# A change to a kernel

A Trainium2 kernel in raw Bass. Each change is traced through the code before it is run; then its result is given, and at the end why.

## The inputs

From the reference program:

~~~python
D_MODEL = 1024
BATCH = 1
SEQ = 512
DEPTH = 2
DEC_BATCH = 8
DEC_SEQ = 1
PAST_LEN = 256
PAGE_SIZE = 128
N_HEADS = 16
HEAD_DIM = D_MODEL // N_HEADS
N_KV = 4
HPG = N_HEADS // N_KV
N_BRANCH = 3
CMP_BLOCK = 32
CMP_HIDDEN = HEAD_DIM
SEL_BLOCK = 64
TOP_N = 16
WINDOW = 512
N_BUCKETS = 32
MAX_EXACT = N_BUCKETS // 2
MAX_DISTANCE = 1024
CONV_W = 3
D_FF = 256 * ((8 * D_MODEL // 3 + 255) // 256)
N_A = DEPTH // 2
N_B = DEPTH - N_A
Q_BLOCK = 32
EPS = 1e-6
kernel_name = 'yoco_shortconv_nsa_decoder_step'
_drawn_inputs = setup_inputs
def setup_inputs(seed: int = 0) -> dict:
    key = jax.random.key(seed)
    ks = iter(jax.random.split(key, 40))
    D = D_MODEL
    def nrm(shape, scale):
        return jax.random.normal(next(ks), shape, jnp.float32) * scale
    n_pages = PAST_LEN // PAGE_SIZE
    n_used = DEC_BATCH * n_pages
    n_pool = n_used + n_used // 4
    win_buf = min(WINDOW, PAST_LEN)
    return {
        'x_prompt': nrm((BATCH, SEQ, D), 1.0),
        'x_sample': nrm((DEC_BATCH, DEC_SEQ, D), 1.0),
        'c_prompt': nrm((BATCH, D), 1.0),
        'c_sample': nrm((DEC_BATCH, D), 1.0),
        'cache_kv': nrm((n_pool, PAGE_SIZE, 4, N_KV, HEAD_DIM), 1.0),
        'cache_win': nrm((DEC_BATCH, win_buf, 2, N_KV, HEAD_DIM), 1.0),
        'state_conv_a': nrm((N_A, DEC_BATCH, CONV_W - 1, D), 1.0),
        'state_ffn_conv': nrm((DEPTH, DEC_BATCH, CONV_W - 1, 2 * D_FF), 1.0),
        'page_table': jax.random.permutation(next(ks), n_pool)[:n_used].reshape(DEC_BATCH, n_pages).astype(jnp.int32),
        'mod_w': nrm((DEPTH, 2, D, 3 * D), 0.5 * D ** -0.5),
        'mod_b': nrm((DEPTH, 2, 3 * D), 0.01),
        'norm_g': 1.0 + nrm((DEPTH, 4, D), 0.05),
        'a_w_in': nrm((N_A, D, 3 * D), D ** -0.5),
        'a_conv_w': nrm((N_A, CONV_W, D), CONV_W ** -0.5),
        'a_conv_b': nrm((N_A, D), 0.01),
        'a_w_out': nrm((N_A, D, D), D ** -0.5),
        'kv_mod_w': nrm((D, 2 * D), 0.5 * D ** -0.5),
        'kv_mod_b': nrm((2 * D,), 0.01),
        'kv_norm_g': 1.0 + nrm((D,), 0.05),
        'w_kv': nrm((D, 6 * N_KV * HEAD_DIM), D ** -0.5),
        'cmp_pe': nrm((2, CMP_BLOCK, HEAD_DIM), 0.1),
        'cmp_w1': nrm((2, CMP_BLOCK * HEAD_DIM, CMP_HIDDEN), (CMP_BLOCK * HEAD_DIM) ** -0.5),
        'cmp_w2': nrm((2, CMP_HIDDEN, HEAD_DIM), CMP_HIDDEN ** -0.5),
        'b_w_qg': nrm((N_B, D, N_HEADS * HEAD_DIM + N_BRANCH * N_HEADS), D ** -0.5),
        'b_w_out': nrm((N_B, N_HEADS * HEAD_DIM, D), (N_HEADS * HEAD_DIM) ** -0.5),
        'rel_bias': nrm((N_BUCKETS, N_HEADS), 0.5),
        'ffn_w_up': nrm((DEPTH, D, 2 * D_FF), D ** -0.5),
        'ffn_conv_w': nrm((DEPTH, CONV_W, 2 * D_FF), CONV_W ** -0.5),
        'ffn_conv_b': nrm((DEPTH, 2 * D_FF), 0.01),
        'ffn_w_down': nrm((DEPTH, D_FF, D), D_FF ** -0.5),
    }
def setup_inputs(seed=0):
    import zlib
    import numpy as np
    out = dict(_drawn_inputs(seed))
    spreads = {}
    factors = {'a_conv_b': 8.0, 'kv_mod_b': 4.819, 'ffn_conv_b': 8.0}
    for name, (base, spread) in spreads.items():
        noise = np.random.default_rng([zlib.crc32(name.encode()), seed]).standard_normal(out[name].shape)
        drawn = base * np.exp(spread * noise) if base else spread * noise
        out[name] = jnp.asarray(drawn.astype(out[name].dtype))
    for name, factor in factors.items():
        out[name] = (out[name] * factor).astype(out[name].dtype)
    return out
~~~

## The kernel

This version passes the check below. Parts that the changes do not touch are left out, as marked.

~~~python
import math
from contextlib import ExitStack
import numpy as np
import concourse.bass as bass
from concourse import mybir
D = 1024
NP = 512
NS = 8
NT = NP + NS
HALF = NT // 2
KT = D // 128
FF = 2816
FT = FF // 128
FH = FT // 2
NC9 = NS + 1
# ... lines 16 to 27 left out
UNITS = [("mix_in", 24), ("mix_out", 8), ("up00", 22), ("down00", 8), ("up01", 22), ("down01", 8),
         ("kv", 12), ("q", 8), ("attn_out", 8), ("up10", 22), ("down10", 8), ("up11", 22), ("down11", 8)]
UBASE, _n = {}, 0
for _name, _c in UNITS:
    UBASE[_name] = _n
# ... lines 33 to 39 left out
MOD_AT = {k: [m[0] for m in MODS].index(k) for k in range(5)}
# ... lines 41 to 53 left out
def constants():
    ident = np.eye(128, dtype=np.float32)
# ... lines 56 to 77 left out
def decoder_step(nc, A, O):
# ... lines 79 to 85 left out
    with ctx:
# ... lines 87 to 99 left out
        h_hi, h_at = place("h_hi", (128, KT, NT), f32r)
# ... lines 101 to 107 left out
        ident = keep("ident", 128, 128)
# ... lines 109 to 118 left out
        up10 = keep("up10", 128, 10, 2 * FT)
# ... lines 120 to 125 left out
        rt = keep("rt", 128, 5)
        r1 = keep("r1", 128, 5)
        rr = keep("rr", 128, 5)
        sw = keep("sw", 128, 5)
        rs2s = keep("rs2s", 128, NS)
# ... lines 131 to 139 left out
        hfs = [hf[0], hf[1], sq]
# ... lines 141 to 163 left out
        gqt = [put(f"gqt{s}", 128, NT) for s in range(2)]
# ... lines 165 to 269 left out
        pu = [ctx.enter_context(nc.psum_tensor(f"pu{s}", [128, 1024], f32)) for s in range(2)]
        pn = ctx.enter_context(nc.psum_tensor("pn", [128, 1024], f32))
        pm = [ctx.enter_context(nc.psum_tensor(f"pm{s}", [128, 512], f32))[:, :] for s in range(2)]
        prod = [p[:, PSO:PSO + NT] for p in pu]
        pnb = [pn[:, 0:512], pn[:, 512:1024]]
        def mod_places(q):
            k, c, _ = MODS[q]
            if k == 2 and c >= 4:
                out, tr = pu[0][:, 512 * (q % 2):512 * (q % 2) + 512], pu[1][:, 512 * (q % 2):512 * (q % 2) + 512]
# ... lines 279 to 291 stand in the diff
        gates_d = nc.dram_tensor("gates_d", [8, 48], f32).ap()
        sems = {}
        def sem(name):
# ... lines 295 to 302 left out
        def turns(e, count, body, first=False):
# ... lines 304 to 318 left out
            def link(self, ins):
                self.mark(ins)
                self.settle()
# ... lines 322 to 350 left out
        S = {n: sem(n) for n in names}
# ... lines 352 to 368 left out
        NEXT = {n: m for (n, _), (m, _) in zip(UNITS, UNITS[1:]) if m not in ("q", "attn_out")}
# ... lines 370 to 402 left out
        def _(sp):
            sp.dma_start(xq[:, :], A["x_sample"].rearrange("b s n -> (b s) n")).then_inc(S["first_in"], 16)
            sp.dma_start(ident[:, :], A["c_ident"]).then_inc(S["first_in"], 16)
            for i in range(4):
                sp.dma_start(xs[:, i, :], A["x_prompt"][0, 128 * i:128 * i + 128, :]).then_inc(S[f"x_in{i}"], 16)
            def mod_weights(q):
                k, c, where = MODS[q]
                last = [p for p in range(q) if MODS[p][2] == where]
                if last:
                    sp.wait_ge(S["mod_done"], last[-1] + 1)
                src = w_kvm if k == 4 else w_mod[k]
                sp.dma_start(mw[where][:, :, :], src[:, :, 512 * c:512 * c + 512]).then_inc(S[f"mod_in_{where}"], 16)
# ... lines 415 to 418 left out
            sp.dma_start(pti[:, :], A["page_table"].rearrange("a b -> (a b)").unsqueeze(0)).then_inc(S["consts_in"], 16)
# ... lines 420 to 464 left out
            def mods_ffn0():
                sp.wait_ge(S["unit_done"], UBASE["up00"])
# ... lines 467 to 486 left out
            for c, slot in enumerate(KV_SLOTS):
                if c == 1:
                    sp.wait_ge(S["unit_done"], UBASE["kv"])
# ... lines 490 to 494 left out
            sp.wait_ge(S["hlo_ready"], 27)
# ... lines 496 to 510 left out
            def q_weights(T):
                gp, it = divmod(T, 2)
                for u in range(2):
                    sp.wait_ge(S["w_lo_ready"], UBASE["q"] + 2 * T + u - 1)
# ... lines 515 to 548 left out
            def bout(i, first):
                for s in range(2):
                    hold(sp, S["w_lo_ready"], UBASE["attn_out"] + 2 * i + s - 1)
# ... lines 552 to 559 left out
            sp.wait_ge(S["mod_done"], 22)
            bout(0, True)
            sp.wait_ge(S["s_sc"], 2)
            cached_rows(1, vld, range(5, NS))
# ... lines 564 to 572 stand in the diff
            ffn_w(1, mods_ffn1)
            for kk in range(2):
                for i in range(4):
                    sp.wait_ge(S["y_kept"], 5 * kk + i + 1)
# ... lines 577 to 582 left out
        def _(pe):
            mm = nc.tensor.matmul
            banks = [pnb[0], pnb[1], pm[0], pm[1]]
            group = [0]
            def tr_group(tiles):
# ... lines 588 to 591 left out
                for src in tiles:
                    k, n = src.shape[0], src.free_size()
                    last = nc.tensor.transpose(banks[t % 4][0:n, col:col + k], src, ident[0:k, 0:k])
# ... lines 595 to 601 left out
                    tr_group([xs[:, i, 128 * k:128 * k + 128] for k in range(4 * kk, 4 * kk + 4)])
            tr_group([xq[:, 128 * k:128 * k + 128] for k in range(KT)])
            pe.wait_ge(S["tables_in"], 16 * N_EARLY)
# ... lines 605 to 613 stand in the diff
                pe.wait_ge(S["tab_set"], 1)
                for c in range(2):
                    t = group[0]
                    pe.wait_ge(S["tr_taken_a" if t % 2 == 0 else "tr_taken_v"], (t - 4) // 2 + 1)
                    mm(banks[t % 4][0:16, :], tab[:, :], line[:, 512 * c:512 * c + 512], start=True, stop=True)\
                        .then_inc(S["tr_done"], 1)
                    group[0] += 1
            def sums(out, acc):
                for i in range(4):
                    mm(out[:, i:i + 1], acc[:, 128 * i:128 * i + 128], ones[:, 0:1], start=True, stop=True)
                mm(out[:, 4:5], acc[:, NT - 128:NT], ones[:, 0:1], start=True, stop=True).then_inc(S["sum_done"], 1)
            def mod_product(q, tiles=range(KT)):
# ... lines 626 to 628 left out
                if q >= 2:
                    pe.wait_ge(S["mod_row"], q - 1)
                for k in tiles:
                    j = k % 4
                    last = mm(mod_places(q)[0][32 * j:32 * j + 32, :], PT[:, R_C + k:R_C + k + 249:8], mw[where][:, k, :],
                              start=(k < 4), stop=(k >= 4))
                if tiles[-1] == KT - 1:
                    last.then_inc(S["mod_done"], 1)
            def mod_transpose(q):
                row, tr = mod_places(q)[1:]
                pe.wait_ge(S["mod_row"], q + 1)
                if q >= 2:
                    pe.wait_ge(S["mod_kept"], q - 1)
                for t in range(4):
                    last = mm(tr[:, NC9 * t:NC9 * t + NC9], row[:, 128 * t:128 * t + 128], sel9[:, :], start=True, stop=True)
                last.then_inc(S["mod_t"], 1)
            def mod_pair(q):
# ... lines 646 to 653 stand in the diff
                mod_product(q + 1, range(4))
                pe.wait_ge(S["x_added"], 8 * b + 8)
                sums(sum_x, xg)
                mod_transpose(q)
                pe.wait_ge(S["g_added"], 8 * b + 8)
                sums(sum_g, gq)
                mod_product(q + 1, range(4, KT))
# ... lines 661 to 673 stand in the diff
            pe.wait_ge(S["tr_taken_v"], 5)
            pe.wait_ge(S["rs_ready"], 1)
            mm(pu[1][:, 0:1], last8[:, :], ss[0:NS, 4:5], start=True, stop=True).then_inc(S["sum_done"], 1)
            spread(rt, pn[:, 0:NP], pn[:, NP:NT], True).then_inc(S["norm_done"], 1)
# ... lines 678 to 687 left out
            def unit(phase, i, s, hi, lo, slot=None, waits=(), tiles=None):
                n = UBASE[phase] + 2 * i + s
                pe.wait_ge(S["w_lo_ready"], n + 1)
                if slot is None:
                    slot = s
                    if not (isinstance(n, int) and n < 2):
                        pe.wait_ge(S["out_taken"], n - 1)
                else:
                    pe.wait_ge(S["out_taken"], n)
# ... lines 697 to 709 left out
            def phase(name, hi, lo, waits=(), extra=None, between=None):
                def body(i, first):
                    if first and between is not None:
                        for k in range(KT):
                            between(k)
                            for u in range(2):
                                unit(name, 0, u, hi, lo, waits=waits, tiles=range(k, k + 1))
# ... lines 717 to 719 left out
                    if first and extra is not None:
                        extra()
                turns(pe, dict(UNITS)[name] // 2, body, first=True)
            def ffn(l, q):
                gates = MOD_AT[2 * l + 1] + 4
# ... lines 725 to 731 stand in the diff
                    mod_transpose(gates)
                    mod_transpose(gates + 1)
                for hh in range(2):
                    if hh == 0:
                        phase(f"up{l}0", h_hi, h_lo, waits=[("hlo_ready", 9 * q + 2)], extra=gate_transposes,
                              between=gate_products)
                    else:
                        phase(f"up{l}1", h_hi, h_lo)
                    phase(f"down{l}{hh}", act_hi, act_lo, waits=[("act_lo_done", FH * (2 * l + hh) + 1)])
            def kept_rows(p):
                pe.wait_ge(S["up10_kept"], 44 * (p + 1))
                for k in range(5):
                    bank = pm[0] if k < 4 else pm[1]
                    last = nc.tensor.transpose(bank[0:88, 128 * (k % 4):128 * (k % 4) + 128],
                                               up10[:, 2 * k:2 * k + 2, :].rearrange("p a b -> p (a b)"), ident[:, :])
                last.then_inc(S["s_tr"], 1)
            def first_two():
                for tiles in (range(4), range(4, KT)):
                    for u in range(2):
                        unit("mix_in", 0, u, h_hi, h_lo, waits=[("hlo_ready", 2)], tiles=tiles)
                pe.wait_ge(S["mod_kept"], 4)
                pe.wait_ge(S["tables_in"], 16 * (N_EARLY + N_LATE))
                for tiles in later_tiles:
                    tr_group([PR[0:n, t, :] for t, n in tiles])
            def mix_in(i, first):
                if first:
                    first_two()
                for u in range(2 if first else 0, 6):
                    unit("mix_in", 3 * i + u // 2, u % 2, h_hi, h_lo)
                    if first and u == 2:
                        pe.wait_ge(S["tr_taken_a"], 8)
                        pe.wait_ge(S["tr_taken_v"], 8)
# ... lines 764 to 776 stand in the diff
            def block_bias(first, last):
                if first == 0:
                    pe.wait_ge(S["s_taken"], 2)
                    pe.wait_ge(S["line_in"], 16)
                for r in range(max(first, 0), last):
                    x0 = 32 * (r - 15) + 481
# ... lines 783 to 794 stand in the diff
            tiles = [okv[:, m, :] for m in range(8)] + [kT[:, m, :] for m in range(4)]
            ordered = [tiles[2 * KV_SLOTS.index(sl) + g] for sl in range(6) for g in range(2)]
            for s3 in range(3):
                for i in range(4):
                    tr_group([ordered[4 * s3 + k][:, 128 * i:128 * i + 128] for k in range(4)])
            for s3 in range(3):
                t = group[0]
                pe.wait_ge(S["tr_taken_a" if t % 2 == 0 else "tr_taken_v"], (t - 4) // 2 + 1)
                for k in range(4):
                    last = nc.tensor.transpose(banks[t % 4][0:NS, 128 * k:128 * k + 128], ordered[4 * s3 + k][:, NP:NT],
                                               ident[:, :])
# ... lines 806 to 819 left out
            def hidden(c):
# ... lines 821 to 823 left out
                nc.tensor.transpose(pnb[1][:, 0:32], per_[c][:, :], ident[0:32, 0:32]).then_inc(S["pe_tr"], 1)
# ... lines 825 to 838 left out
            def compressed(c):
                pe.wait_ge(S["hid_act"], c + 1)
                if c == 0:
                    mm(pnb[1][:, 0:160], w2b[:, 0, :], hx[:, :, :], start=True, stop=True).then_inc(S["cmp_done"], 1)
# ... lines 843 to 855 left out
            pe.wait_ge(S["mod_kept"], 20)
            for k in range(KT):
                pe.wait_ge(S["hlo_ready"], 9 * 3 + 2 + k)
# ... lines 859 to 875 left out
            for P in range(PAIRS):
# ... lines 877 to 879 left out
                if P == 1:
# ... lines 881 to 883 left out
                    nc.tensor.transpose(pm[0][0:NS, 192:240], gT[:, NP:NT], ident[0:48, 0:48]).then_inc(S["g_tr"], 1)
# ... lines 885 to 888 left out
            pe.wait_ge(S["out_taken"], UBASE["attn_out"])
# ... lines 890 to 934 left out
            pe.wait_ge(S["out_taken"], UBASE["attn_out"])
# ... lines 936 to 938 left out
            def key_transposes(b):
# ... lines 940 to 943 left out
                elif b == 1:
                    pe.wait_ge(S["mod_row"], 22)
# ... lines 946 to 950 left out
            pe.wait_ge(S["mod_kept"], 22)
# ... lines 952 to 967 left out
            mm(s_new[:, 80:408], tabr[:, :], srow[:, :], start=True, stop=True).then_inc(S["sn_done"], 1)
# ... lines 969 to 977 left out
            for k in range(8):
# ... lines 979 to 983 left out
                mm(pnb[k % 2], vblk[:, gp, 128 * t:128 * t + 128], pcT[gp][:, :], start=True, stop=True).then_inc(S["c_out"], 1)
# ... lines 985 to 990 left out
            nc.tensor.transpose(pm[1][0:64, 256:384], Sa[:, 528:592], ident[:, :]).then_inc(S["sP_tr"], 1)
            pe.wait_ge(S["p_set"], 1)
            o_all = pnb[0][:, 0:256]
            for bh in range(2):
                for bl in range(4):
                    pe.wait_ge(S[f"pages_in{4 * bh + bl}"], 64 + 96)
                for j in range(4):
                    for bl in range(4):
                        last = mm(o_all[32 * bl:32 * bl + 32, :], pTm[:, j, 4 * bh + bl, :], vld[4 * bh + bl][:, j, :],
# ... lines 1000 to 1003 left out
            mm(o_all, pTn[0:8, 0, :], kvs[:, 768:1024], start=False, stop=False)
            mm(o_all, pTn[0:8, 1, :], kvs[:, 1280:1536], start=False, stop=False)
            mm(o_all, pTn[0:64, 2, :], vcs[:, :], start=False, stop=True).then_inc(S["sv_done"], 1)
            pe.wait_ge(S["oR_kept"], 1)
            for gp in range(2):
                last = nc.tensor.transpose(pm[1][:, 128 * gp:128 * gp + 128], oR[:, 128 * gp:128 * gp + 128], ident[:, :])
# ... lines 1010 to 1024 stand in the diff
                if n >= 4:
                    pe.wait_ge(S["y_kept"], n - 3)
                for k in range(4):
                    pe.wait_ge(S["x_updated"], 4 * kk + k + 2)
                    if i < 4:
                        last = nc.tensor.transpose(banks[n % 4][:, 128 * k:128 * k + 128],
                                                   x[:, 4 * kk + k, 128 * i:128 * i + 128], ident[:, :])
                    else:
                        last = nc.tensor.transpose(banks[n % 4][0:NS, 128 * k:128 * k + 128], x[:, 4 * kk + k, NP:NT],
                                                   ident[:, :])
                last.then_inc(S["y_tr"], 1)
        @block.scalar
        def _(act):
            fn = nc.scalar.activation
            banks = [pnb[0], pnb[1], pm[0], pm[1]]
            def split_hi(phase, i, s, first=False):
                w_wait(act, phase, i, s)
                if not first:
                    act.wait_ge(S["unit_done"], UBASE[phase] + 2 * i + s - 1)
                k = KOF[phase]
                fn(w_hi[s][:, 0:k, :], w_raw[s][:, 0:k, :], ACT.Copy).then_inc(S["w_hi_ready"], 1)
            def rows(first, last):
                for q in range(first, last):
                    out, row, _ = mod_places(q)
                    act.wait_ge(S["mod_done"], q + 1)
                    if q >= 2:
                        act.wait_ge(S["mod_t"], q - 1)
                    fn(row, out, ACT.Copy).then_inc(S["mod_row"], 1)
            def root(out, src, n):
                fn(out[:, :], src, ACT.Sqrt, scale=1.0 / D, bias=epst[:, 0:1]).then_inc(S["rms_ready"], 1)
            def affine(q, scale, shift, tiles=range(KT), src=nt):
                for k in range(tiles[0], tiles[-1] + 2):
                    if k <= tiles[-1]:
                        act.wait_ge(S["t_ready"], 8 * q + k + 1)
                        if 8 * q + k >= 3:
                            act.wait_ge(S["hlo_ready"], 9 * ((8 * q + k - 3) // 8) + (8 * q + k - 3) % 8 + 2)
                        fn(hfs[k % 3][:, 0:NP], src[k % 2][:, 0:NP], ACT.Identity, bias=shift[:, k, 0:1], scale=scale[:, k, 0:1])\
                            .then_inc(S["hf_ready"], 1)
                    if k > tiles[0]:
                        act.wait_ge(S["hf_ready"], 8 * q + k)
                        fn(h_hi[:, k - 1, 0:NP], hfs[(k - 1) % 3][:, 0:NP], ACT.Copy).then_inc(S["hhi_ready"], 1)
            def table_group(t, tiles):
                act.wait_ge(S["tr_done"], t + 1)
                col = 0
                for tile, n in tiles:
# ... lines 1070 to 1075 stand in the diff
            act.wait_ge(S["first_in"], 32)
            fn(sqj[0:NS, :], xq[:, :], ACT.Square, accum_out=ss[0:NS, 4:5]).then_inc(S["ss_added"], 1)
            for i in range(4):
                act.wait_ge(S[f"x_in{i}"], 16)
                act.wait_ge(S["ss_added"], i + 1)
                fn(sqj[:, :], xs[:, i, :], ACT.Square, accum_out=ss[:, i:i + 1]).then_inc(S["ss_added"], 1)
                if i == 3:
                    act.wait_ge(S["ss_added"], 5)
                    fn(rt[:, :], ss[:, :], ACT.Sqrt, scale=1.0 / D, bias=epst[:, 0:1]).then_inc(S["rms_ready"], 1)
# ... lines 1085 to 1089 left out
            act.wait_ge(S["norm_done"], 1)
# ... lines 1091 to 1093 left out
            fn(lrow[:, 0:512], banks[2][0:16, :], ACT.Copy, scale=-1.0).then_inc(S["tr_taken_a"], 1)
# ... lines 1095 to 1100 left out
            sh, s_, _ = site(0)
# ... lines 1102 to 1106 left out
            def mix_in(i, first, last_turn=False):
                for u in range(6):
# ... lines 1109 to 1113 left out
                    fn((sg, yb[0], af)[part][:, :], prod[u % 2], ACT.Copy).then_inc(S["out_taken"], 1)
# ... lines 1115 to 1132 left out
            act.wait_ge(S["hlo_ready"], 9)
# ... lines 1134 to 1137 left out
            def out_phase(name, b, second=False):
# ... lines 1139 to 1141 left out
                def body(i, first, last_turn=False):
                    for s in range(2):
                        n, k = UBASE[name] + 2 * i + s, 2 * i + s
                        act.wait_ge(S["unit_done"], n + 1)
                        if not second:
                            act.sem_inc(S["passed"], 1)
                            fn(o[:, bass.ds(k, 1), :].rearrange("p a n -> p (a n)"), prod[s], ACT.Copy).then_inc(S["out_taken"], 1)
                        if not last_turn:
                            split_hi(name, i + 1, s)
                        elif b is None and name in NEXT:
                            split_hi(NEXT[name], 0, s)
                        if b is not None:
# ... lines 1154 to 1156 left out
                            hold(act, S["out_taken"], n + 1)
# ... lines 1158 to 1161 left out
                            fn(ok[:, 0:NP], ok[:, 0:NP], ACT.Copy, scale=gate[:, bass.ds(k, 1), 0:1].rearrange("p a n -> p (a n)"))\
                                .then_inc(S["go_ready"], 1)
                            if b < 3:
                                if not first:
                                    act.wait_ge(S["g_added"], 8 * b + k - 1)
# ... lines 1167 to 1174 stand in the diff
                body(3, False, last_turn=True)
            def up_phase(name, half):
                def body(i, first, last_turn=False):
                    for s in range(2):
# ... lines 1179 to 1185 left out
                        fn(ub[s][:, 2:2 + NT], prod[s], ACT.Copy).then_inc(S["out_taken"], 1)
                        if not last_turn:
                            split_hi(name, i + 1, s)
                        else:
                            split_hi(NEXT[name], 0, s)
# ... lines 1191 to 1199 left out
                body(FH - 1, False, last_turn=True)
            def boundary(b, q, m, name, after=lambda: None):
                sh, s_, _ = site((1, 4, 3)[b])
                rows(m, m + 1)
# ... lines 1204 to 1218 stand in the diff
                    act.wait_ge(S["ub_zero"], 2)
                up_phase(f"up{l}0", 2 * l)
                out_phase(f"down{l}0", None)
                up_phase(f"up{l}1", 2 * l + 1)
                out_phase(f"down{l}1", 2 * l + 1, second=True)
            def history_out(l):
# ... lines 1225 to 1227 left out
                fn(st[:, 0:4, :], pm[0][0:88, :].rearrange("p (a c) -> p a c", a=4), ACT.Copy)
                fn(st[:, 4, :], pm[1][0:88, 0:128], ACT.Copy).then_inc(S["s_taken"], 1)
# ... lines 1230 to 1235 left out
            def mix_state():
                act.wait_ge(S["s_tr"], 1)
                fn(st_z[:, :], pm[0][0:80, 0:128], ACT.Copy).then_inc(S["s_taken"], 1)
# ... lines 1239 to 1247 left out
            act.wait_ge(S["t_ready"], 24)
            fn(rstd[:, 0:NP], r2p, ACT.Copy)
            fn(rstd[:, NP:NT], rs2s[:, :], ACT.Copy).then_inc(S["rstd_set"], 1)
            for c in range(6):
                for s in range(2):
                    m = 2 * c + s
                    act.wait_ge(S["unit_done"], UBASE["kv"] + m + 1)
                    dst = okv[:, m, :] if m < 8 else kT[:, m - 8, :]
                    if m == 8:
                        act.wait_ge(S["hlo_ready"], 27)
                    fn(dst, prod[s], ACT.Copy).then_inc(S["out_taken"], 1)
# ... lines 1259 to 1288 left out
            def odd_half(c):
                act.wait_ge(S["hid_odd"], c + 1)
                fn(hodd[:, :], pm[0][:, 0:162], ACT.Copy).then_inc(S["odd_kept"], 1)
            def gelu(c):
                act.wait_ge(S["hid_lin"], c + 1)
                fn(hz[:, :, :], hy[:, :, :], ACT.Tanh, scale=math.sqrt(2.0 / math.pi)).then_inc(S["hid_tanh"], 1)
# ... lines 1295 to 1309 left out
            sh, s_, _ = site(2)
# ... lines 1311 to 1315 left out
            fn(gT[:, :], pu[1][0:48, PSO:PSO + NT], ACT.Exp, scale=-1.0).then_inc(S["g_kept"], 1)
# ... lines 1317 to 1319 left out
            def queries(P):
                n = UBASE["q"] + P
                act.wait_ge(S["unit_done"], n + 1)
                fn(qT[:, P, :], prod[P % 2], ACT.Copy, scale=-0.125).then_inc(S["out_taken"], 1)
                if P < 6:
                    split_hi("q", P // 2 + 1, P % 2)
                act.wait_ge(S["out_taken"], n + 1)
                fn(qs[:, P, :], qT[:, P, NP:NT], ACT.Copy, scale=-1.0).then_inc(S["q_in_sb"], 1)
# ... lines 1328 to 1330 left out
            fn(gat[:, :, :], pm[0][:, 0:192].rearrange("p (i n) -> p i n", i=4), ACT.Copy).then_inc(S["g_kept"], 1)
            fn(gts[:, :], pm[0][0:NS, 192:240], ACT.Copy).then_inc(S["g_kept"], 1)
# ... lines 1333 to 1349 left out
            def keep_t(s):
# ... lines 1351 to 1354 left out
                fn(PTb[2 * (s % 2)][:, 0:W], pm[0][:, 0:W], ACT.Copy).then_inc(S["PT_kept_a"], 1)
# ... lines 1356 to 1391 left out
            for b in range(NS):
# ... lines 1393 to 1395 left out
                fn(ksT[b % 4][:, 0, :], (pm[0], pu[0][:, 0:512])[b % 2], ACT.Copy).then_inc(S["sk_sb_a"], 1)
            for gp in range(2):
                act.wait_ge(S["c_tr"], gp + 1)
                fn(pcT[gp][:, :], pm[gp], ACT.Copy).then_inc(S["c_trk"], 1)
# ... lines 1400 to 1404 left out
            fn(pTn[0:8, 0:2, :], pm[1][0:8, 0:256].rearrange("p (k r) -> p k r", k=2), ACT.Copy).then_inc(S["sP_kept"], 1)
            fn(pTn[0:64, 2, :], pm[1][0:64, 256:384], ACT.Copy).then_inc(S["sP_kept"], 1)
            act.wait_ge(S["s_sc"], 2)
            for k in range(KT):
                act.wait_ge(S["c_added"], k + 1)
                fn(h_hi[:, k, 0:NP], qT[:, k, 0:NP], ACT.Copy).then_inc(S["oh_ready"], 1)
# ... lines 1411 to 1423 left out
            fn(h_hi[:, :, NP:NT], oS[:, :, :], ACT.Copy).then_inc(S["oh_ready"], 1)
# ... lines 1425 to 1442 left out
        def _(dve):
# ... lines 1444 to 1470 left out
            v.reciprocal(rt[:, :], rt[:, :]).then_inc(S["rs_ready"], 1)
# ... lines 1472 to 1491 left out
            def mods(first, last):
                for q in range(first, last):
                    dve.wait_ge(S["mod_t"], q + 1)
                    ft = 24 * MODS[q][0] + 4 * MODS[q][1]
                    v.tensor_tensor(modT[:, ft:ft + 4, :], mod_places(q)[2].rearrange("p (t r) -> p t r", t=4),
                                    wide(PT[:, ft:ft + 4], NC9), ALU.add).then_inc(S["mod_kept"], 1)
            def norm_scale(k, kept, t0=0, t1=KT):
                s_ = site(k)[1][:, t0:t1, :]
                dve.wait_ge(S["mod_kept"], kept)
                ch.link(v.scalar_tensor_tensor(s_, s_, 1.0, wide((PTv(R_NG + 16 * k, 8) if k < 4 else PTv(R_KVG, 8))[:, t0:t1], NC9),
                                               ALU.add, ALU.mult))
            def norm_gate(k, kept):
                gate = site(k)[2]
                dve.wait_ge(S["mod_kept"], kept)
                v.tensor_tensor(gate, gate, wide(PTv(R_NG + 16 * k + 8, 8), NC9), ALU.mult).then_inc(S["gate_set"], 1)
            rs_s = rstd[:, NP:NT].unsqueeze(1).to_broadcast([128, KT, NS])
            def modulate(q, scale, shift, tiles=range(KT)):
                t0, t1 = tiles[0], tiles[-1] + 1
                for k in range(t0, t1 + 2):
                    if k < t1:
                        if 8 * q + k >= 2:
                            dve.wait_ge(S["hf_ready"], 8 * q + k - 1)
                        v.tensor_tensor(nt[k % 2][:, 0:NP], x[:, k, 0:NP], rstd[:, 0:NP], ALU.mult).then_inc(S["t_ready"], 1)
                    if k == t0 + 1:
                        a, r = ts[:, t0:t1, :], rs_s[:, t0:t1, :]
                        ch.link(v.tensor_tensor(a, x[:, t0:t1, NP:NT], r, ALU.mult))
                        ch.link(v.tensor_tensor(a, a, scale[:, t0:t1, 1:NC9], ALU.mult))
                        ch.link(v.tensor_tensor(a, a, shift[:, t0:t1, 1:NC9], ALU.add))
                        ch.link(v.tensor_copy(h_hi[:, t0:t1, NP:NT], a))
                        last = v.tensor_tensor(h_lo[:, t0:t1, NP:NT], a, h_hi[:, t0:t1, NP:NT].bitcast(f32), ALU.subtract)
                        if t0 == 0:
                            last.then_inc(S["hlo_ready"], 1)
                        else:
                            ch.link(last)
                    if k > t0 + 1:
# ... lines 1527 to 1533 stand in the diff
                dve.wait_ge(S["norm_done"], 8)
                dve.wait_ge(S["gs_ready"], 32)
                dve.wait_ge(S["go_ready"], 32)
                ch.link(v.tensor_tensor(ts[:, :, :], o[:, :, NP:NT], rs3_s, ALU.mult))
                v.tensor_tensor(x[:, :, NP:NT], x[:, :, NP:NT], ts[:, :, :], ALU.add).then_inc(S["x_updated"], 1)
                for k in range(KT):
                    ch.link(v.tensor_tensor(nt[k % 2][:, 0:NP], o[:, k, 0:NP], pu[0][:, 0:NP], ALU.mult))
                    v.tensor_tensor(x[:, k, 0:NP], nt[k % 2][:, 0:NP], x[:, k, 0:NP], ALU.add).then_inc(S["x_updated"], 1)
            def boundary(b, q, m):
                sh, s_, _ = site((1, 4, 3)[b])
                dve.wait_ge(S["rms_ready"], 2 * b + 2)
                v.reciprocal(r1[:, :], r1[:, :]).then_inc(S["rs_ready"], 1)
                dve.wait_ge(S["rs_ready"], 2 * b + 2)
                ch.mark(v.tensor_tensor(rr[:, :], r1[:, :], r1[:, :], ALU.mult))
# ... lines 1548 to 1553 left out
                v.tensor_scalar(ss[:, :], sw[:, :], 0.0, None, ALU.max).then_inc(S["s2_ready"], 1)
                dve.wait_ge(S["rms_ready"], 2 * b + 3)
                v.reciprocal(rt[:, :], rt[:, :]).then_inc(S["rs_ready"], 1)
                def samples(t0, t1):
                    a = ts[:, t0:t1, :]
                    ch.link(v.tensor_tensor(a, x[:, t0:t1, NP:NT], rs2_s[:, t0:t1, :], ALU.mult))
                    ch.link(v.tensor_tensor(a, a, s_[:, t0:t1, 1:NC9], ALU.mult))
                    ch.link(v.tensor_tensor(a, a, sh[:, t0:t1, 1:NC9], ALU.add))
                    if b == 2 and t0 == 0:
                        dve.wait_ge(S["mod_done"], m + 4)
                    ch.link(v.tensor_copy(h_hi[:, t0:t1, NP:NT], a))
                    return v.tensor_tensor(h_lo[:, t0:t1, NP:NT], a, h_hi[:, t0:t1, NP:NT].bitcast(f32), ALU.subtract)
                dve.wait_ge(S["norm_done"], 2 * b + 2)
                for k in range(KT):
                    ch.link(v.tensor_tensor(nt[k % 2][:, 0:NP], o[:, k, 0:NP], r1p, ALU.mult))
                    if k == 0:
                        ch.mark(v.tensor_tensor(ts[:, :, :], o[:, :, NP:NT], rs1_s, ALU.mult))
                    ch.link(v.tensor_tensor(x[:, k, 0:NP], nt[k % 2][:, 0:NP], x[:, k, 0:NP], ALU.add))
                    if k == 0:
# ... lines 1573 to 1575 left out
                        dve.wait_ge(S["norm_done"], 2 * b + 3)
                        ch.link(v.tensor_copy(rs2s[:, :], rs2))
                        dve.wait_ge(S["g_added"], 8 * b + 8)
                    else:
                        dve.wait_ge(S["hf_ready"], 8 * q + k - 1)
# ... lines 1581 to 1587 stand in the diff
            def conv(y, u, w, b, history_term):
                ch.link(v.tensor_scalar(y[:, :], u[:, 2:2 + NT], w[2], b, ALU.mult, ALU.add))
                ch.mark(v.tensor_tensor(y[:, NP:NT], y[:, NP:NT], history_term, ALU.add))
                ch.link(v.scalar_tensor_tensor(y[:, 0:NP], u[:, 1:1 + NP], w[1], y[:, 0:NP], ALU.mult, ALU.add))
                return v.scalar_tensor_tensor(y[:, 0:NP], u[:, 0:NP], w[0], y[:, 0:NP], ALU.mult, ALU.add)
            def split_lo(n, s, k):
                dve.wait_ge(S["w_hi_ready"], n + 1)
                v.tensor_tensor(w_lo[s][:, 0:k, :], w_raw[s][:, 0:k, :], w_hi[s][:, 0:k, :].bitcast(f32), ALU.subtract)\
                    .then_inc(S["w_lo_ready"], 1)
            def out_splits(name):
                dve.wait_ge(S["w_lo_ready"], UBASE[name] + 2)
                k = KOF[name]
                with dve.Fori(1, 4) as i:
                    for s in range(2):
                        split_lo(UBASE[name] + 2 * i + s, s, k)
                for s in range(2):
                    split_lo(UBASE[NEXT[name]] + s, s, KT)
            def out_phase(name, b, second=False):
                if not second:
                    dve.wait_ge(S["w_lo_ready"], UBASE[name] + 2)
                def body(i, first, last=False):
                    for s in range(2):
# ... lines 1610 to 1612 left out
                        if second:
                            dve.wait_ge(S["unit_done"], n + 1)
                            v.tensor_tensor(ok, ok, prod[s], ALU.add).then_inc(S["out_taken"], 1)
# ... lines 1616 to 1623 left out
                        if b < 3:
# ... lines 1625 to 1628 left out
                            dve.wait_ge(S["xg_ready"], 8 * b + k + 1)
                            if first and s == 0:
                                v.tensor_copy(xg[:, :], nt[s][:, :]).then_inc(S["x_added"], 1)
# ... lines 1632 to 1639 stand in the diff
                body(3, False, True)
            split_lo(0, 0, KT)
            split_lo(1, 1, KT)
# ... lines 1643 to 1645 left out
            sh, s_, _ = site(0)
            modulate(0, s_, sh, range(4))
# ... lines 1648 to 1650 left out
            modulate(0, s_, sh, range(4, KT))
            def mix(i, first):
                for e in range(2):
# ... lines 1654 to 1661 left out
                    dve.wait_ge(S["out_taken"], 6 * i + 3 * e + 2)
# ... lines 1663 to 1672 left out
                    dve.wait_ge(S["out_taken"], 6 * i + 3 * e + 3)
                    if first and e == 0:
                        dve.wait_ge(S["hlo_ready"], 9)
# ... lines 1676 to 1686 left out
            def ffn_pairs(l, half, half_l):
                gates = MOD_AT[2 * l + 1] + 4
                def body(i, first, last=False):
                    j = FH * half + i
                    for s in range(2):
                        n = UBASE[f"up{l}{half_l}"] + 2 * i + s
                        dve.wait_ge(S["out_taken"], n + 1)
# ... lines 1694 to 1699 left out
                        if first and half_l == 0 and s == 0:
                            dve.wait_ge(S["w_lo_ready"], UBASE[f"up{l}0"] + 2)
# ... lines 1702 to 1718 left out
            dve.wait_ge(S["w_lo_ready"], UBASE["kv"] + 2)
# ... lines 1720 to 1758 left out
            sh, s_, _ = site(2)
# ... lines 1760 to 1770 left out
            def bias(s, f):
# ... lines 1772 to 1779 left out
                v.tensor_tensor_reduce(out=Ss[f][:, 0:W], in0=sbank[s % 2][f][:, 0:W], in1=Hb[k][:, 0:W][:, ::-1],
                                       scale=1.0, scalar=3.0e38, op0=ALU.add, op1=ALU.min, accum_out=mn[:, r:r + 1])\
                    .then_inc(S["S_biased"], 1)
            def keep_t(s):
# ... lines 1784 to 1787 left out
                v.tensor_copy(PTb[2 * (s % 2) + 1][:, 0:W], pm[1][:, 0:W]).then_inc(S["PT_kept_v"], 1)
# ... lines 1789 to 1798 left out
            def gather(P):
                dve.wait_ge(S["O_done"], 8 * P + 8)
                v.tensor_copy(qT[:, P, 0:NP], pu[1][:, 512 * (P % 2):512 * (P % 2) + 512]).then_inc(S["pair_done"], 1)
# ... lines 1802 to 1825 left out
            rows = sc[:, :, :, :].rearrange("p i e n -> p (i e) n")
            ch.link(v.tensor_reduce(cm[:, :], rows, AX.X, ALU.max))
            ch.link(v.tensor_scalar(cm[:, :], cm[:, :], FLOOR, None, ALU.max))
            v.tensor_tensor(rows, rows, wide(cm[:, :], 16), ALU.subtract).then_inc(S["c_max"], 1)
            sample_queries()
            mods(20, 22)
            for b in range(NS):
# ... lines 1833 to 1835 left out
                v.tensor_copy(ksT[b % 4][:, 1, :], (pm[1], pu[0][:, 512:1024])[b % 2]).then_inc(S["sk_sb_v"], 1)
# ... lines 1837 to 1853 left out
            v.tensor_tensor(rows, rows, wide(cd[:, :], 16), ALU.mult).then_inc(S["c_prob"], 1)
# ... lines 1855 to 1904 left out
        def _(pool):
            g = nc.gpsimd
            def split_lo(phase, i, s):
                n, k = UBASE[phase] + 2 * i + s, KOF[phase]
                pool.wait_ge(S["w_hi_ready"], n + 1)
                g.tensor_tensor(w_lo[s][:, 0:k, :], w_raw[s][:, 0:k, :], w_hi[s][:, 0:k, :].bitcast(f32), ALU.subtract)\
                    .then_inc(S["w_lo_ready"], 1)
# ... lines 1912 to 1931 left out
            def out_phase(name, b):
# ... lines 1933 to 1936 left out
                def body(i, first, last_turn=False):
                    for s in range(2):
# ... lines 1939 to 1947 left out
                        if not (last_turn and s == 1):
# ... lines 1949 to 1955 left out
                        if first and s == 0:
                            if b > 0:
                                pool.wait_ge(S["sum_done"], 3 * b + 1)
                            g.tensor_copy(gq[:, :], gqt[s][:, :]).then_inc(S["g_added"], 1)
                        else:
# ... lines 1961 to 1968 stand in the diff
                body(3, False, last_turn=True)
            def lows(q):
                pool.wait_ge(S["hlo_ready"], 9 * q + 1)
                for k in range(KT):
                    pool.wait_ge(S["hhi_ready"], 8 * q + k + 1)
                    g.tensor_tensor(h_lo[:, k, 0:NP], hfs[k % 3][:, 0:NP], h_hi[:, k, 0:NP].bitcast(f32), ALU.subtract)\
                        .then_inc(S["hlo_ready"], 1)
            def up_phase(name, half, half_l):
                def body(i, first, last_turn=False):
                    j = FH * half + i
                    for s in range(2):
                        pool.wait_ge(S["out_taken"], UBASE[name] + 2 * i + s + 1)
                        g.tensor_copy(up10[:, :, bass.ds(FH * half_l + i + FT * s, 1)].rearrange("p t o -> p (t o)"),
# ... lines 1982 to 1998 left out
            pool.wait_ge(S["unit_done"], UBASE["kv"] + 1)
            g.memset(w2b[:, :, :], 0.0).then_inc(S["w1_zero"], 1)
            for c in range(2):
                pool.wait_ge(S["out_taken"], UBASE["q"])
# ... lines 2003 to 2057 left out
~~~

## The check

Each version is built for the chip and then run in the instruction-level simulator with its race detector on. The run must end, and the outputs must be finite and agree with the reference within bounds. A version can fail by a data race, a semaphore race, a deadlock, NaN or inf, wrong values, a read of memory that it has not written, or a refusal by the build. The simulator fills memory that was never written with NaN and refuses most reads of bytes that still belong to an earlier tile.

## Change 1, to the kernel above

~~~diff
--- before.py
+++ after.py
@@ -279,13 +279,13 @@
             elif k in (0, 1, 3) and c >= 4 or q in (2, 3):
                 out, tr = pm[q % 2], pnb[q % 2]
             elif k in (1, 3, 4) and c in (1, 3):
-                out, tr = pm[q % 2], pm[q % 2]
+                out, tr = pm[q % 2], pm[1][:, 4 * NC9 * (q % 2):4 * NC9 * (q % 2) + 4 * NC9]
             else:
                 out, tr = pu[q % 2][:, 0:512], pu[q % 2][:, 512:1024]
             row = (mrow if k == 2 and c < 4 else sqt if q in (2, 3) or k in (1, 3, 4) and c in (1, 3) else nt if k in (0, 2) else hf if k == 4 or c < 4 else sqt)[q % 2][:, 0:512]
             return out, row, tr[:, 0:4 * NC9]
         sum_o, sum_x, sum_g = pnb[0][:, 0:5], pnb[1][:, 0:5], pu[0][:, 800:805]
-        rs1, rs2 = pm[0][:, 0:NS], pm[1][:, 0:NS]
+        rs1, rs2 = pm[0][:, 128 - NS:128], pm[1][:, 128 - NS:128]
         r1p, r2p = pnb
         sbank = [[pu[0][:, 0:512], pu[0][:, 512:1024]], pnb]
         lines_d = nc.dram_tensor("lines_d", [16, 1024], f32).ap()
@@ -564,9 +564,10 @@
             with sp.Fori(1, 4) as i:
                 bout(i, False)
             sp.wait_ge(S["unit_done"], UBASE["attn_out"] + 1)
-            for q in range(22, 25):
+            for q in range(22, 24):
                 mod_weights(q)
             def mods_ffn1():
+                mod_weights(24)
                 sp.wait_ge(S["unit_done"], UBASE["up10"])
                 for q in range(25, 28):
                     mod_weights(q)
@@ -605,9 +606,9 @@
             tr_group([PR[0:n, t, :] for t, n in first_tiles])
             def spread(r, prompt, sample, first=False):
                 for i in range(4):
-                    mm(prompt[:, 128 * i:128 * i + 128], r[:, i:i + 1].to_broadcast([128, 128]), ident[:, :], start=True, stop=True)
+                    nc.tensor.transpose(prompt[:, 128 * i:128 * i + 128], r[:, i:i + 1].to_broadcast([128, 128]), ident[:, :])
                 if not first:
-                    return mm(sample, r[:, 4:5].to_broadcast([128, 128]), ident[:, 128 - NS:128], start=True, stop=True)
+                    return nc.tensor.transpose(sample, r[:, 4:5].to_broadcast([128, 128]), ident[:, :])
                 return mm(sample, r[0:NS, 4:5].to_broadcast([NS, 128]), ident[0:NS, 0:NS], start=True, stop=True)
             def line_groups():
                 pe.wait_ge(S["consts_in"], 16 * N_CONSTS)
@@ -646,8 +647,10 @@
                 for step in (mod_product, mod_transpose):
                     step(q)
                     step(q + 1)
-            def mod_boundary(q, b, first=lambda: None):
+            def mod_boundary(q, b, n, first=lambda: None):
+                pe.wait_ge(S["out_taken"], n - 1)
                 mod_product(q)
+                pe.wait_ge(S["out_taken"], n)
                 pe.wait_ge(S["sq_added"], 8 * b + 8)
                 sums(sum_o, sq)
                 first()
@@ -661,13 +664,14 @@
                 if b < 2:
                     pe.wait_ge(S["s_taken"], b + 1)
                 pe.wait_ge(S["rs_ready"], 2 * b + 2)
-                spread(r1, r1p, rs1).then_inc(S["norm_done"], 1)
+                spread(r1, r1p, pm[0][:, 0:128]).then_inc(S["norm_done"], 1)
                 pe.wait_ge(S["rs_ready"], 2 * b + 3)
-                spread(rt, r2p, rs2).then_inc(S["norm_done"], 1)
+                spread(rt, r2p, pm[1][:, 0:128]).then_inc(S["norm_done"], 1)
                 mod_transpose(q + 1)
                 pe.wait_ge(S["t_ready"], 8 * (1, 2, 4)[b] + 1)
                 mod_product(q + 2)
                 mod_product(q + 3)
+                pe.wait_ge(S["mod_row"], q + 4)
                 mod_transpose(q + 2)
                 mod_transpose(q + 3)
             pe.wait_ge(S["tr_taken_a"], 5)
@@ -725,7 +729,7 @@
                 pe.wait_ge(S["s_taken"], 1 + l)
                 def gate_products(k):
                     if k in (4, 7):
-                        pe.wait_ge(S["mod_kept"], gates)
+                        pe.wait_ge(S["mod_kept"], gates if k == 7 else gates - 2)
                         mod_product(gates + k // 7)
                 def gate_transposes():
                     pe.wait_ge(S["t_ready"], 8 * q + 8)
@@ -764,13 +768,11 @@
                         mod_pair(4)
             turns(pe, 4, mix_in, first=True)
             phase("mix_out", act_hi, act_lo, waits=[("mix_lo", 1)])
-            pe.wait_ge(S["out_taken"], UBASE["up00"])
             pe.wait_ge(S["z10_kept"], KT)
             nc.tensor.transpose(pm[0][0:80, 0:128], z10[:, :, :].rearrange("p a b -> p (a b)"), ident[:, :])\
                 .then_inc(S["s_tr"], 1)
-            mod_boundary(6, 0)
+            mod_boundary(6, 0, UBASE["up00"])
             ffn(0, 1)
-            pe.wait_ge(S["out_taken"], UBASE["kv"])
             def first_kept_rows():
                 pe.wait_ge(S["s_taken"], 1)
                 kept_rows(0)
@@ -783,12 +785,10 @@
                     prev = mm(pm[0][:, 16 * r:16 * r + 16], line2[:, x0:x0 + 128], tabp[:, :], start=True, stop=True)
                 if last == 28:
                     prev.then_inc(S["cb_done"], 1)
-            mod_boundary(12, 1, first_kept_rows)
+            mod_boundary(12, 1, UBASE["kv"], first_kept_rows)
             def biases(k):
-                if k == 4:
-                    pe.wait_ge(S["mod_kept"], 16)
-                if k >= 4:
-                    block_bias(7 * k - 28, 7 * k - 21)
+                if k >= 1:
+                    block_bias(4 * k - 4, 4 * k)
             phase("kv", h_hi, h_lo, waits=[("hlo_ready", 9 * 2 + 2)], between=biases)
             pe.wait_ge(S["out_taken"], UBASE["q"])
             pe.wait_ge(S["cb_kept"], 1)
@@ -1010,15 +1010,14 @@
             last.then_inc(S["oR_tr"], 1)
             pe.wait_ge(S["olo_ready"], 9)
             phase("attn_out", h_hi, h_lo)
-            pe.wait_ge(S["out_taken"], UBASE["up10"])
-            mod_boundary(22, 2)
+            mod_boundary(22, 2, UBASE["up10"])
             ffn(1, 4)
             pe.wait_ge(S["sq_added"], 32)
             sums(sum_o, sq)
             kept_rows(1)
             pe.wait_ge(S["out_taken"], UBASE["down11"] + 8)
             pe.wait_ge(S["rs_ready"], 8)
-            spread(r1, pu[0][:, 0:512], pu[1][:, 0:NS]).then_inc(S["norm_done"], 1)
+            spread(r1, pu[0][:, 0:512], pu[1][:, 0:128]).then_inc(S["norm_done"], 1)
             pe.wait_ge(S["s_taken"], 3)
             for n in range(10):
                 kk, i = divmod(n, 5)
@@ -1070,6 +1069,14 @@
                     last = fn(PT[:, 128 * tile:128 * tile + n], banks[t % 4][:, col:col + n], ACT.Copy)
                     col += n
                 last.then_inc(S["tr_taken_a"], 1)
+            def affine_row(q, scale, shift, tiles):
+                for k in tiles:
+                    act.wait_ge(S["t_ready"], 8 * q + k + 1)
+                    act.wait_ge(S["hlo_ready"], 9 * ((8 * q + k - 3) // 8) + (8 * q + k - 3) % 8 + 2)
+                    fn(hfs[k % 3][:, 0:NP], gqt[k % 2][:, 0:NP], ACT.Identity, bias=shift[:, k, 0:1], scale=scale[:, k, 0:1])\
+                        .then_inc(S["hf_ready"], 1)
+                    act.wait_ge(S["hf_ready"], 8 * q + k + 1)
+                    fn(h_hi[:, k, 0:NP], hfs[k % 3][:, 0:NP], ACT.Copy).then_inc(S["hhi_ready"], 1)
             load_tables(act, early, "tables_in", N_EARLY)
             act.wait_ge(S["ones_set"], 1)
             fn(warm[:, :], epst[:, :], ACT.Sqrt)
@@ -1167,8 +1174,8 @@
                                 act.wait_ge(S["go_ready"], 8 * b + k + 1)
                                 hold(act, S["gs_ready"], 8 * b + k + 1)
                                 fn(gqt[s][:, :], ok, ACT.Square).then_inc(S["gq_ready"], 1)
-                        if last_turn and s == 0 and b is not None and name in NEXT:
-                            split_hi(NEXT[name], 0, 0)
+                    if last_turn and b is not None and name in NEXT:
+                        split_hi(NEXT[name], 0, 0)
                 body(0, True)
                 with act.Fori(1, 3) as i:
                     body(i, False)
@@ -1204,15 +1211,13 @@
                 act.wait_ge(S["sum_done"], 3 * b + 2)
                 root(r1, sum_o, b)
                 after()
+                split_hi(name, 0, 1)
                 act.wait_ge(S["s2_ready"], b + 1)
                 root(rt, ss[:, :], b)
                 rows(m + 1, m + 2)
-                split_hi(name, 0, 1)
-                affine(q, s_, sh, range(2), gqt)
-                rows(m + 2, m + 3)
-                affine(q, s_, sh, range(2, 4), gqt)
-                rows(m + 3, m + 4)
-                affine(q, s_, sh, range(4, KT), gqt)
+                affine_row(q, s_, sh, range(2))
+                rows(m + 2, m + 4)
+                affine_row(q, s_, sh, range(2, KT))
             def ffn(l, q):
                 rows(MOD_AT[2 * l + 1] + 4, MOD_AT[2 * l + 1] + 6)
                 if l == 1:
@@ -1527,7 +1532,7 @@
                         dve.wait_ge(S["hhi_ready"], 8 * q + k - 1)
                         v.tensor_tensor(h_lo[:, k - 2, 0:NP], hfs[(k - 2) % 3][:, 0:NP], h_hi[:, k - 2, 0:NP].bitcast(f32),
                                         ALU.subtract).then_inc(S["hlo_ready"], 1)
-            rs1_s, rs2_s, rs3_s = (r.unsqueeze(1).to_broadcast([128, KT, NS]) for r in (rs1, rs2s[:, :], pu[1][:, 0:NS]))
+            rs1_s, rs2_s, rs3_s = (r.unsqueeze(1).to_broadcast([128, KT, NS]) for r in (rs1, rs2s[:, :], pu[1][:, 128 - NS:128]))
             def last_update():
                 dve.wait_ge(S["rms_ready"], 8)
                 v.reciprocal(r1[:, :], r1[:, :]).then_inc(S["rs_ready"], 1)
@@ -1581,7 +1586,7 @@
                     v.tensor_tensor(gqt[k % 2][:, 0:NP], x[:, k, 0:NP], r2p, ALU.mult).then_inc(S["t_ready"], 1)
                     if k == 0:
                         samples(0, 4).then_inc(S["hlo_ready"], 1)
-                    if k == 3:
+                    if k == 5:
                         mods(m + 2, m + 4)
                         norm_scale((1, 4, 3)[b], m + 4, 4, KT)
                         ch.link(samples(4, KT))
@@ -1632,8 +1637,6 @@
                             else:
                                 dve.wait_ge(S["x_added"], 8 * b + k)
                                 v.tensor_tensor(xg[:, :], xg[:, :], nt[s][:, :], ALU.add).then_inc(S["x_added"], 1)
-                        if last and s == 0 and name in NEXT:
-                            split_lo(UBASE[NEXT[name]], 0, KT)
                 body(0, True)
                 with dve.Fori(1, 3) as i:
                     body(i, False)
@@ -1961,8 +1964,9 @@
                             pool.wait_ge(S["g_added"], 8 * b + k)
                             g.tensor_tensor(gq[:, :], gq[:, :], gqt[s][:, :], ALU.add).then_inc(S["g_added"], 1)
                     if last_turn and name in NEXT:
-                        pool.wait_ge(S["w_lo_ready"], UBASE[NEXT[name]] + 1)
-                        split_lo(NEXT[name], 0, 1)
+                        for s in range(2):
+                            pool.wait_ge(S["w_lo_ready"], UBASE[NEXT[name]] + s)
+                            split_lo(NEXT[name], 0, s)
                 body(0, True)
                 with pool.Fori(1, 3) as i:
                     body(i, False)
~~~

### Trace

1. Hunks in order.
   - `mod_places`: the transposes of the c 1/3 modulation chunks move from `pm[q % 2]` to `pm[1]`, 36 columns per parity. `rs1`, `rs2` move to columns 120:128.
   - Sync queue: `mod_weights(24)` moves into `mods_ffn1`.
   - `spread`: three matmuls become transposes, and the sample one is now 128 wide.
   - `mod_boundary`: gains `n` and waits on `out_taken` n-1 and n. Its samples are spread into `pm[0][:, 0:128]` and `pm[1][:, 0:128]`, and a `mod_row` wait is added.
   - `gate_products`: its `mod_kept` wait for k=4 is lowered by 2.
   - Callers lose their `out_taken` waits. `biases` writes `pm[0]` from k=1 and loses `mod_kept` 16.
   - The last spread goes to `pu[1][:, 0:128]`.
   - ScalarE: new `affine_row`, `split_hi` calls moved, and `rows(m + 2, m + 4)` merged.
   - VectorE: `rs3_s` is shifted, the second modulation half moves from `k == 3` to `k == 5`, and a `split_lo` is dropped.
   - GpSimd: takes both next-phase low splits.

2. Spread. `r[:, i:i + 1].to_broadcast([128, 128])` transposed gives out[m, n] = r[n], the same as the product with `ident`. For samples the old code took ident columns 120..127, so r[120..127]. The new code writes all 128 columns, and `rs1`, `rs2` and `rs3_s` read 120:128. Values agree, fp32 on both sides, 512 bytes inside one bank.

3. Does `mod_product(q)` overwrite an untaken output? For b=0, n is `UBASE["up00"]` = 32. `out_taken` >= 31 covers units 0..30. Unit 31 is odd and sits in `pu[1]`. q = 6 goes to `pu[0]`, last used by unit 30. The wait for 32 comes before the sums and before q+1, which uses `pu[1]`. The same parity holds for 12 and 22.

4. Low splits. `split_hi(NEXT[name], 0, 0)` follows both s steps, and slot 1 follows `root(r1...)`. GpSimd does all its `g_added` work before it waits for `w_hi_ready` of slot 1. ScalarE gets there after `sum_done` 3b+2, which needs `sq_added` and `x_added` only. No cycle. `w_lo_ready` is now raised by GpSimd after waits for base+0 and base+1, so the two splits stay in sequence.

5. `mod_weights(24)`. Product 24 needs it before the first up10 unit. `mods_ffn1` issues it before its `unit_done` wait. The body of `ffn_w` is left out, so where the call falls among the weight loads cannot be settled. Nothing printed makes it wait on product 24.

6. Second modulation half, b=0, q=1, m=6. The VectorE loop raises `t_ready` for each k and only afterwards tests
   `if k == 5: mods(m + 2, m + 4)`, `norm_scale(..., 4, KT)`.
   The old test was `k == 3`, so `modT` tiles 4..7 were complete before the `t_ready` increment of k=4.
   Running the new loop: k=2, 3, 4 raise `t_ready` to 11, 12, 13, and no mods run. At k=5 VectorE waits for `hf_ready` >= 8+4 = 12, multiplies into `gqt[1]`, and raises `t_ready` to 14. Only then does it run `mods(8, 10)` and `norm_scale`.

7. Does ScalarE wait for that writing some other way? `affine_row(q, s_, sh, range(2, KT))` is printed whole. At k=4 it waits for
   - `t_ready` >= 8+4+1 = 13, raised by the k=4 multiply;
   - `hlo_ready` >= 9*((8+4-3)//8) + (9 % 8) + 2 = 9+1+2 = 12. With nine increments per q, 9 come from q=0, then one from `samples(0, 4)` (10), then lows 0 and 1 (11, 12).

   Neither follows `mods(8, 10)`. It then reads `bias=shift[:, 4, 0:1]` and `scale=scale[:, 4, 0:1]`. Those are tile 4 of the site, and `norm_scale(..., 4, KT)` writes the scale part of it.

8. Could `rows(m + 2, m + 4)` before it supply the order? It waits for `mod_done` 9 and 10 and raises `mod_row`. That comes before the PE's `mod_transpose(q + 2)`, which itself comes before the VectorE adds. ScalarE is thus on the producing side of this chain, and nothing returns to it. `mod_kept` is not waited on in `affine_row`, and the final increment of `norm_scale` goes only to VectorE's own chain through `ch.link`.

9. Timing of the same pair. ScalarE's k=3 affine raises `hf_ready` to 12. ScalarE then does one 512-wide copy and may start k=4. VectorE, released by the same 12, does a 512-wide multiply reading PSUM, then the adds and scaling. The read of tile 4 can come first. At k=5 ScalarE waits for `t_ready` 14, also raised before the mods, so tile 5 is exposed too. For k=6, VectorE raises `t_ready` 15 after the mods, so tiles 6 and 7 are ordered.

10. Does `mod_kept` protect elsewhere? `gate_products` at k=4 waits for gates-2 = 8, so the first two boundary mods. Product 10 goes to `pm[0]`, whose row 8 was copied before `mod_row` 10. Transpose 8 now reads from `pm[1]`, so this closes. `biases` writes `pm[0]` by the same argument: row 14 has left it.

11. `pm[1]` sharing. `mod_transpose(8)` writes `pm[1]` columns 0:36 and raises `mod_t` to 9. `mod_transpose(9)` writes columns 36:72 next, waiting only for `mod_row` 10 and `mod_kept` 8. VectorE's `mods` for q=8 waits for `mod_t` 9 and reads `pm[1]` columns 0:36. Nothing keeps that read apart from the PE write in the same bank. The Trainium skill's PSUM page says a TensorE write and a VectorE read of one bank and quadrant collide even on disjoint columns. Before, the two parities had separate banks. This is a second unordered pair.

12. Weighing. Step 7 leaves tiles 4 and 5 of scale and shift read by ScalarE with no order against the VectorE writes, at the first boundary, on every schedule. Step 11 adds a bank conflict at nearly the same place. Stale or unwritten scale values, as NaN or an uninitialised read, would be a consequence of the same missing order. The forecast is that the race detector reports a data race first, with an unwritten read the nearest alternative.

Verdict before the run: it fails with a data race (chance of passing: 4 in 100).

### Result

The version read memory that it had not written, or went out of bounds.

~~~text
RuntimeError: Attempt to read data for sbuf tensor modT_60 (id: 17) accessed memory that's uninitialized
~~~

## Trying a fix

Steps 6, 7 and 9 found it: the unwritten `modT_60` in the message is tile 4 of `shift` or `scale`, read early. The second half must again precede the `t_ready` increment for k=4, hence `k == 3`. A `mod_t` wait also separates step 11's bank accesses.

~~~diff
--- before.py
+++ after.py
@@ -1587,5 +1587,6 @@
                     if k == 0:
                         samples(0, 4).then_inc(S["hlo_ready"], 1)
-                    if k == 5:
+                    if k == 3:
+                        dve.wait_ge(S["mod_t"], m + 4)
                         mods(m + 2, m + 4)
                         norm_scale((1, 4, 3)[b], m + 4, 4, KT)
~~~

At k=3 VectorE needs only the affines of k=0 and 1, and ScalarE's `rows(m + 2, m + 4)` follows those two, so both transposes can finish and the new wait closes no cycle. Scale and shift are then complete before `t_ready` 8q+5. The risk is a second fault hidden behind the first, in the moved splits or the late `mod_weights(24)`, whose surroundings are left out. A pass is more likely than not. Chance of passing: 77 in 100.

The patched version passed the check.

The run confirms that ordering the second half before the k=4 signal removes the failure; the patched version was not run on a chip. The patch cures the fault and gives up only the later placement of that block. The `mod_t` wait was not tested alone, so its need is not proven by a run. The cause reads `modT_60` as tile 4, but "sbuf tensor modT_60" names the whole tensor; the tile comes from the trace.

## Why change 1 failed

The rule comes from the code: a ScalarE read of scale or shift is ordered after VectorE's writes only by the semaphores in front of it. Before the change, the block under `if k == 3:` ran ahead of the increment that ScalarE awaits for tile 4.

A chip could be harmed (not run): the Trainium skill's architecture overview says engines synchronise only through semaphores, so ScalarE could use leftover SBUF bytes as scale and shift.

The trace in hindsight. Steps 6 to 9 reached the cause and their counts hold. Step 12 went wrong. It forecast that "the race detector reports a data race first" and ranked the unwritten read second, without weighing that this was the first write of those tiles. Step 9 already had ScalarE owing one copy after `hf_ready` 12, while VectorE owed a 512-wide multiply, two adds and the scaling. The message shows that the read came first and met memory that was never written.

Step 4 misstates what `sum_done` 3b+2 needs. One increment comes from the `last8` product, so 3b+2 is reached by `sums(sum_o, sq)`: it needs `sq_added` but not `x_added`, and it also stands behind the two `out_taken` waits and `mod_product(q)`. None of these printed waits needs slot 1 of the next phase, so the step's conclusion of no cycle is not upset.

Step 1 miscounts `spread`: two `mm` calls become transposes, and the third, `return mm(sample, r[0:NS, 4:5]...`, stays a matmul. Step 10 says that transpose 8 reads from `pm[1]`; it reads `row` in SBUF and writes `pm[1]`, from which VectorE reads it. Neither slip touches the cause.

Step 11's pair is a second real gap: `mods` of q=8 could start at `mod_t` 9 while `mod_transpose(9)` still writes `pm[1]`. The patched version does not have it, since `dve.wait_ge(S["mod_t"], m + 4)` waits for 10 at m=6. No message shows that conflict.

To carry over. When a block that writes data read by another engine moves later in a loop, recount which semaphore values the reader waits for and whether at least one of them is still reached only after the write. If the late write is the first to those bytes, estimate which side arrives first, since an early read meets unwritten memory.
